# Forward pass of a hybrid transformer with attention, state-space and expert blocks

A Trainium2 kernel in Tile, and a series of changes to it. Each change is traced through the code, then its result is given.

The residual stream stays in SBUF as `xT`, eight 128-row tiles of 256 tokens, and each block normalises it, runs its projections and adds the result back through `resid` or `resid_c`. Most weights come in by DMA on the sync queue into `raw` or `more` tiles and are split into `whi` and `wlo`; TensorE multiplies them with split activations in three products that accumulate in PSUM tags `acc` and `s`, while `sm` and `po` serve other results. ScalarE applies activations and copies, and VectorE does elementwise work and the residual additions. Each `self.load` calls `filler`, which writes one queued `ada_steps` step between the weight loads, and `fin` turns eight finished steps into one set of modulation columns. Tracked accesses to each tile give the waits between engines, and each tag hands out its slots in the order of first writes.

## The inputs

The reference program's inputs, by name, type and shape:

~~~text
x: float32 [1, 256, 1024]
c: float32 [1, 1024]
positions: int32 [1, 256]
ada_w: float32 [2, 1024, 6144]
ada_b: float32 [2, 6144]
norm_g: float32 [2, 2, 1024]
mla_w_in: float32 [1, 1024, 672]
mla_q_norm: float32 [1, 384]
mla_kv_norm: float32 [1, 256]
mla_w_uq: float32 [1, 384, 1536]
mla_w_ukv: float32 [1, 256, 2048]
mla_w_out: float32 [1, 1024, 1024]
ssm_w_in: float32 [1, 1024, 5152]
ssm_conv_w: float32 [1, 4, 3072]
ssm_conv_b: float32 [1, 3072]
ssm_dt_bias: float32 [1, 32]
ssm_a_log: float32 [1, 32]
ssm_d: float32 [1, 32]
ssm_norm: float32 [1, 2048]
ssm_w_out: float32 [1, 2048, 1024]
ffn_w_gate: float32 [1, 1024, 2816]
ffn_w_up: float32 [1, 1024, 2816]
ffn_w_down: float32 [1, 2816, 1024]
moe_w_router: float32 [1, 1024, 8]
moe_w_gate: float32 [1, 8, 1024, 2816]
moe_w_up: float32 [1, 8, 1024, 2816]
moe_w_down: float32 [1, 8, 2816, 1024]
final_norm: float32 [1024]
ffn1_norm_2: float32 [2, 1024]
ffn1_wg_2: float32 [2, 1024, 2816]
ffn1_wu_2: float32 [2, 1024, 2816]
ffn1_wd_2: float32 [2, 2816, 1024]
mix_norm_2: float32 [2, 1024]
w_in_2: float32 [2, 1024, 4888]
cmpk_pos_2: float32 [2, 32, 64]
cmpk_w1_2: float32 [2, 2048, 128]
cmpk_w2_2: float32 [2, 128, 64]
cmpv_pos_2: float32 [2, 32, 64]
cmpv_w1_2: float32 [2, 2048, 128]
cmpv_w2_2: float32 [2, 128, 64]
w_branch_nsa_2: float32 [2, 512, 1024]
w_branch_moba_2: float32 [2, 512, 1024]
w_out_2: float32 [2, 1024, 1024]
ffn2_norm_2: float32 [2, 1024]
ffn2_wg_2: float32 [2, 1024, 2816]
ffn2_wu_2: float32 [2, 1024, 2816]
ffn2_wd_2: float32 [2, 2816, 1024]
final_norm_2: float32 [1024]
~~~

## The kernel

This version passes the check below. Parts that the changes do not touch are left out, as marked.

~~~python
from contextlib import ExitStack
import numpy as np
import concourse.bass as bass
import concourse.tile as tile
from concourse import mybir
F32 = mybir.dt.float32
F32R = mybir.dt.float32r
BF16 = mybir.dt.bfloat16
I32 = mybir.dt.int32
U32 = mybir.dt.uint32
AF = mybir.ActivationFunctionType
ALU = mybir.AluOpType
AX = mybir.AxisListType
P = 128
T = 256
D = 1024
KT = 8
FT = 22
EPS = 1e-6
NEG = -1e30
GUESS = float(0x5F3759DF - (1 << 22) - (1 << 31))
TINY = 1e-30
NE = 8
_OFF = {}
def _consts():
# ... lines 26 to 43 left out
    put("trig", (r[:, None] > r[None, :]))
    put("iota", np.broadcast_to(r[None, :], (P, P)))
    put("mqk", np.where(r[None, :] <= r[:, None], 0.0, NEG))
    put("msl", np.where(r[:, None] <= r[None, :], 0.0, NEG))
    end = np.arange(15) * 16 + 31
    put("mcmp", np.concatenate([np.where(end[None] <= r[:, None], 0.0, NEG),
                                np.where(end[None] <= (r + P)[:, None], 0.0, NEG)], 1))
    put("cvalid", np.stack([(r >= 31), np.ones(P)], 1))
    inv = (np.float32(10000.0) ** (-np.arange(0, 64, 2, dtype=np.float32) / np.float32(64))).astype(np.float32)
    sgn = np.where((r // 32) % 2 == 0, -1.0, 1.0)[:, None]
# ... lines 54 to 56 left out
    ang = (np.tile(end, 2).astype(np.float32)[None, :] * inv[r % 32][:, None]).astype(np.float32)
# ... lines 58 to 62 left out
_C = _consts()
class K:
    def __init__(self, tc, ins, out, ctx):
        self.tc, self.nc, self.i, self.out = tc, tc.nc, ins, out
        pool = lambda name, bufs, **k: ctx.enter_context(tc.tile_pool(name=name, bufs=bufs, **k))
        self.pc = pool("const", 1)
# ... lines 69 to 72 left out
        self.fill = []
        self.fins = []
        self.lag = 0
        self.frx, self.nfr = None, 0
        self.more, self.nload = None, 0
        self.part = None
        self.pin = False
# ... lines 80 to 82 left out
    def name(self, s):
        self.uid += 1
        return f"{s}_{self.uid}"
    def psum(self, tag, bufs, shape, dt):
        return self.ps.tile(list(shape), dt, tag=tag, bufs=bufs, name=self.name(tag))
    def acc(self, shape=(P, 2, T), dt=F32):
        return self.psum("acc", 2, shape, dt)
    def s(self, shape=(P, 2, T), dt=F32):
        return self.psum("s", 3, shape, dt)
    def sm(self, shape, dt=F32):
        return self.psum("sm", 2, shape, dt)
    def po(self, shape=(P, 2, T), dt=F32):
        return self.psum("po", 1, shape, dt)
    def c(self, name):
        o, n = _OFF[name]
        return self.cst[:, o : o + n]
    def raw(self):
        self.nload += 1
        if self.more and self.nload % 9 < 4:
            return self.more.tile([P, 2048], F32, tag="more", bufs=4, name=self.name("more"))
        return self.pw.tile([P, 2048], F32, tag="raw", bufs=self.nraw, name=self.name("raw"))
    def parts(self, n, shape=None):
        r = []
        for s, b in (("whi", self.nhi), ("wlo", self.nlo)):
            t = self.pw.tile([P, 1024], F32R, tag=s, bufs=b, name=self.name(s))[:, :n]
# ... lines 108 to 112 left out
    def split(self, src):
        nc = self.nc
        nk, shape = src.shape[1], list(src.shape[2:])
        n = int(np.prod(shape))
        hs, ls = [], []
        step = max(1, 1024 // n)
        for k0 in range(0, nk, step):
            m = min(step, nk - k0)
            hi, lo = self.parts(m * n, [m] + shape)
            i = nc.scalar.copy(hi, src[:, k0 : k0 + m])
            if self.pin:
                self.tc.keep_in_program_order(i)
            nc.vector.tensor_sub(lo, src[:, k0 : k0 + m], hi)
            hs += [hi[:, k] for k in range(m)]
            ls += [lo[:, k] for k in range(m)]
        return hs, ls
    def load(self, w, k0, nk, n0, n, raw=None):
        self.filler()
        r = self.raw()[:, : nk * n].rearrange("p (k n) -> p k n", k=nk)
        self.nc.sync.dma_start(r, w[k0 * P : (k0 + nk) * P, n0 : n0 + n].rearrange("(k p) n -> p k n", p=P))
        return r
    def wtiles(self, w, kt, n0, n, first=()):
        k0 = 0
        while k0 < kt:
            nk = min(2048 // n, kt - k0)
            for k, (hi, lo) in enumerate(zip(*self.split(first.pop(0) if first else self.load(w, k0, nk, n0, n)))):
                yield k0 + k, hi, lo
            k0 += nk
    def mm3(self, out, whi, wlo, xhi, xlo, first, last):
        mm = self.nc.tensor.matmul
        mm(out, whi, xhi, start=first, stop=False, skip_group_check=True)
        mm(out, whi, xlo, start=False, stop=False, skip_group_check=True)
        mm(out, wlo, xhi, start=False, stop=last, skip_group_check=True)
    def gemm(self, w, kt, n0, n, x, s=False):
        a = (self.s if s else self.acc)()
        for _ in self.gemm_steps(w, kt, n0, n, x, a):
            pass
        return a
# ... lines 151 to 157 left out
    def rstd(self, *groups, bcast=True, fold=0, gap=0):
        s = self.stats(*groups, fold=fold)
        for _ in range(gap):
            self.fin()
        return self.rstd_tail(s, bcast)
    def stats(self, *groups, fold=0):
# ... lines 164 to 166 left out
        s = self.pn.tile([P, 4, n, 2], F32, tag="ms", bufs=2, name=self.name("ms"))
# ... lines 168 to 182 left out
    def fold(self, sqs, n):
# ... lines 184 to 189 left out
        return [a[:, :1], b][: 1 + (n < 2)] if n else sqs
    def sums(self, ms, sqs, first):
        sqs = [sq[:, j] for sq in sqs for j in range(sq.shape[1])]
        for sq in sqs:
# ... lines 194 to 197 left out
    def square(self, x, part=None, new="sq"):
        o = self.pn.tile([P, 2, T], F32, tag=new, bufs=2 if new == "sq" else 1, name=self.name(new))[:, : x.shape[1]]
# ... lines 200 to 218 left out
    def spread(self, r):
        dg = self.pn.tile([P, 2, P], F32, tag="dg", bufs=2, name=self.name("dg"))
# ... lines 221 to 225 left out
    def norm(self, xs, d, g, hi, lo, shift=None, src=None, gap=0):
        nc = self.nc
        rb = self.rstd((src or xs, d), fold=1 if d == D else 2, gap=gap)
        self.norm_apply(rb, xs, range(len(xs)), g, hi, lo, shift)
    def norm_apply(self, rb, xs, ks, g, hi, lo, shift=None):
        nc = self.nc
        for k in ks:
            x = xs[k]
            u = self.pn.tile([P, T], F32, tag="u", bufs=3, name=self.name("u"))
# ... lines 235 to 243 left out
    def hilo(self, pool, n):
        return tuple([t[:, k] for k in range(n)] for t in self.hilo_t(pool, (P, n, T)))
# ... lines 246 to 251 left out
    def hilo_t(self, pool, shape):
        return tuple(pool.tile(list(shape), F32R, name=self.name("hl"), tag=self.name("hl")) for _ in range(2))
    def slot(self, pool, dt=F32, tag="g4", bufs=None):
        return pool.tile([P, 4, T], dt, tag=tag, bufs=bufs or self.nslot, name=self.name(tag))
# ... lines 256 to 261 left out
    def setup(self, p):
        nc, i, pc = self.nc, self.i, self.pc
        self.cst = pc.tile([P, _C.shape[1]], F32, name="cst")
        self.ident = self.c("ident")
        o = _OFF["tri"][0]
        ct = pc.tile([8, P], F32, name="ct")
# ... lines 268 to 272 left out
        self.ones = pc.tile([P, P], F32, name="ones")
# ... lines 274 to 279 left out
        self.cond = pc.tile([P, 8], F32, name="cond")
        nc.scalar.activation(self.cond, pt, AF.Silu)
        s = self.pn.tile([P, 4, 1, 2], F32, tag="ms", bufs=2, name=self.name("ms"))
        sq = p.tile([P, D], F32, tag="qT", bufs=3, name="sq0")
# ... lines 284 to 286 left out
        self.xT = pc.tile([P, KT, T], F32, name="xT")
# ... lines 288 to 298 left out
        self.modc = [pc.tile([P, 48], F32, name=f"mod{l}") for l in range(2)]
        self.gs = [pc.tile([P, 2, 8], F32, name=f"gs{l}") for l in range(2)]
        return s
    def setup2(self):
# ... lines 303 to 313 left out
        self.brow = self.pc.tile([P, 2, 32], F32, name="brow")
        d2 = self.pc.tile([2, 16], F32, name="d2")
# ... lines 316 to 321 left out
        self.dcol = self.pc.tile([P, 16], F32, name="dcol")
        nc.vector.tensor_copy(self.dcol, pd)
        self.rows([("conv_w", v("ssm_conv_w", "a w (k p) -> (a w k) p"), 96)], "c", nc.sync, raw[:, 256 : 384])
        self.wr = self.pc.tile([P, 8, 8], F32, name="wr")
        nc.sync.dma_start(self.wr, i["moe_w_router"][0].rearrange("(k p) e -> p k e", p=P))
    def rows(self, entries, tag, dma=None, t=None):
        nc, pc = self.nc, self.pc
        n = sum(r for _, _, r in entries)
        if t is None:
            t = self.pn.tile([P, T], F32, tag="u", bufs=3, name=f"rows{tag}")[:, :P]
# ... lines 332 to 337 left out
        ctile = pc.tile([P, n], F32, name=f"cols{tag}")
# ... lines 339 to 343 left out
    def ada_first(self, b):
        nc = self.nc
        w = self.i["ada_w"][0, :, :2048].rearrange("(k p) (s n) -> p k s n", p=P, s=2)
        pr = self.s([P, 512])
        for k0 in (0, 4):
            r = self.raw().rearrange("p (k n) -> p k n", k=4)
            for s in range(2):
                last = nc.sync.dma_start(r[:, :, s * 256 : s * 256 + 256], w[:, k0 : k0 + 4, s, b * 256 : (b + 1) * 256])
            self.cond_mm(pr, [r[:, k] for k in range(4)], k0)
        pm = self.cond_sum(pr)
        s2 = slice(2 * b, 2 * b + 2)
        m = self.modc[0][:, :16].rearrange("p (s k) -> p s k", s=2)[:, :, s2]
        ab = self.cols["ada_b"][:, :16].rearrange("p (s k) -> p s k", s=2)[:, :, s2]
        nc.vector.tensor_add(m, pm.rearrange("p (s k) -> p s k", s=2), ab)
        nc.vector.scalar_tensor_tensor(self.gs[0][:, 0, s2], m[:, 1], 1.0, self.cols["norm_g"][:, s2], ALU.add, ALU.mult)
        return last
    def cond_mm(self, pr, rs, k0):
        for k, r in enumerate(rs, k0):
            q = 32 * (k % 4)
            self.nc.tensor.matmul(pr[q : q + 32], self.cond[:, k : k + 1].broadcast_to([P, 32]), r, start=k < 4, stop=k >= 4,
                                  skip_group_check=True)
    def cond_sum(self, pr):
        row = self.pn.tile([P, 2, T], F32, tag="sq", bufs=2, name=self.name("row")).rearrange("p a b -> p (a b)")
        self.nc.scalar.copy(row, pr)
        pm = self.po([P, 4])
        for j in range(4):
            self.nc.tensor.matmul(pm[:, j : j + 1], row[:, j * P : (j + 1) * P], self.c("sel4"), start=True, stop=True)
        return pm
    def ada_steps(self, l, j):
        nc = self.nc
        st = {}
        def step(k):
            def f():
                self.nfr += 1
                if self.frx and self.nfr % 3 == 0:
                    r = self.frx.tile([P, D], F32, tag="frx", bufs=1, name=self.name("frx"))
                else:
                    r = self.pa.tile([P, D], F32, tag="fr", bufs=2, name=self.name("fr"))
                nc.sync.dma_start(r, self.i["ada_w"][l, k * P : (k + 1) * P, j * D : (j + 1) * D])
                if k == 0:
                    st["a"] = self.pa.tile([P, D], F32, tag="ada", bufs=2, name=self.name("ada"))
                a, c = st["a"], self.cond[:, k : k + 1]
                if k == 0:
                    nc.scalar.mul(a, r, c)
                else:
                    nc.vector.scalar_tensor_tensor(a, r, c, a, ALU.mult, ALU.add)
            return f
        def fin():
            pm = self.sm([P, 8])
            with self.tc.issue_after(self.wide.ins):
                for q in range(8):
                    nc.tensor.matmul(pm[:, q : q + 1], st["a"][:, q * P : (q + 1) * P], self.ones[:, :1], start=True, stop=True)
            m = self.mod(l, j)
            nc.vector.tensor_add(m, pm, self.cols["ada_b"][:, l * 48 + j * 8 : l * 48 + j * 8 + 8])
            if j % 3 == 1:
                ng = self.cols["norm_g"][:, l * 16 + (j // 3) * 8 : l * 16 + (j // 3) * 8 + 8]
                nc.vector.scalar_tensor_tensor(self.gs[l][:, j // 3], m, 1.0, ng, ALU.add, ALU.mult)
        return [step(k) for k in range(8)], fin
    def fillers(self, jobs):
        for s, fin in jobs:
            self.fill += s
            self.fins.append((len(self.fill), fin))
    def filler(self, n=1):
        for _ in range(n):
            if self.fill:
                self.fill.pop(0)()
            self.fins = [(k - 1, f) for k, f in self.fins]
            if self.lag and self.fins and self.fins[0][0] < -self.lag and len(self.fins) != self.held:
                self.fins.pop(0)[1]()
    def fin(self):
        k, f = self.fins.pop(0)
        self.filler(k)
        f()
    def flush(self):
        while self.fins:
            self.fin()
    def mod(self, l, j):
        return self.modc[l][:, j * 8 : (j + 1) * 8]
    def xtiles(self):
        return [self.xT[:, k] for k in range(KT)]
    def xpairs(self):
        return [self.xT[:, k : k + 2] for k in range(0, KT, 2)]
    def xnorm(self, h, g, shift=None, gap=0):
        self.norm(self.xtiles(), D, g, h[0], h[1], shift, self.xpairs(), gap)
        return h
    def xlate(self, g, first=None, p=None):
        nc = self.nc
        h = self.h2
        if first is not None:
            gg = self.p2.tile([P, KT], F32, tag="gg", bufs=1, name="gg")
            nc.vector.tensor_mul(gg, g, first)
            g = gg
        for k, x in enumerate(self.xtiles()):
            nc.scalar.mul(h[0][k], x, g[:, k : k + 1])
            nc.vector.scalar_tensor_tensor(h[1][k], x, g[:, k : k + 1], h[0][k], ALU.mult, ALU.subtract)
        rb = self.p2.tile([P, T], F32, tag="rb", bufs=1, name=self.name("rb"))
        if first is None:
            nc.vector.tensor_copy(rb, self.rstd((self.xpairs(), D), fold=2))
            return h, rb, self.rtok[:, 0]
        sqs = []
        for j, x in enumerate(self.xpairs()):
            if j:
                o = self.pn.tile([P, 2, T], F32, tag="sq", bufs=2, name=self.name("sq"))
            else:
                o = p.tile([P, 2, T], F32, name="part2")
            for b in range(2):
                k = 2 * j + b
                nc.scalar.activation(o[:, b], x[:, b], AF.Square, scale=first[:, k : k + 1])
            if j in (1, 2):
                nc.vector.tensor_add(sqs[0], sqs[0], o)
            else:
                sqs.append(o)
        s = p.tile([P, 7, 2], F32, name="s7")
        h1, h2, r, y1, y2, w, m = (s[:, j] for j in range(7))
        ms = self.sm([P, 2, 2])
        self.sums(ms[:, 0], self.fold([self.part, self.square(self.xpairs()[3])], 1), True)
        self.sums(ms[:, 1], self.fold(sqs, 1), False)
        self.part = None
        nc.vector.tensor_scalar(h1, ms[:, 0], 0.5 / D, 0.5 * EPS, ALU.mult, ALU.add)
        self.newton(h1, r, y1, w)
        nc.vector.scalar_tensor_tensor(m, ms[:, 1], 0.5 / D, y1, ALU.mult, ALU.mult)
        nc.vector.tensor_mul(m, m, y1)
        nc.vector.tensor_scalar_add(h2, m, 0.5 * EPS)
        self.newton(h2, r, y2, w)
        nc.vector.tensor_mul(y2, y2, y1)
        nc.vector.tensor_copy(rb, self.spread(y2))
        def update():
            r1 = self.spread(y1)
            for k, x in enumerate(self.xtiles()):
                nc.vector.scalar_tensor_tensor(x, x, first[:, k : k + 1], r1, ALU.mult, ALU.mult)
        return h, rb, update
    def resid(self, a, n0, g, last=True):
        for j in range(2):
            k = n0 // P + j
            x = self.xT[:, k]
            self.nc.vector.scalar_tensor_tensor(x, a[:, j], g[:, k : k + 1], x, ALU.mult, ALU.add)
        if last:
            self.resid_sq(n0)
    def resid_c(self, a, n0, s):
        k = n0 // P
        x = self.xT[:, k : k + 2]
        self.nc.vector.scalar_tensor_tensor(x, a, s, x, ALU.mult, ALU.add)
        self.resid_sq(n0)
    def resid_sq(self, n0):
        if n0 < 768:
            self.part = self.square(self.xT[:, n0 // P : n0 // P + 2], self.part, "sq" if n0 else "part")
    def swiglu(self, g, shift, wg, wu, wd, out, late=False, first=None):
        nc = self.nc
        with ExitStack() as c:
            p = c.enter_context(self.tc.tile_pool(name=self.name("ff"), bufs=1, reuse_waits="tile"))
            if late:
                h, rb, update = self.xlate(g, first, p)
                rb = rb[:, None, :].broadcast_to([P, 2, T])
            else:
                h = self.xnorm(self.hilo(p, KT), g, shift, 2)
                self.held = 4
            ft = self.hilo_t(p, (P, FT, T))
            f = tuple([t[:, k] for k in range(FT)] for t in ft)
            for j in range(11):
                if late and first is not None and j == 2:
                    update()
                a = self.gemm(wg, KT, j * 256, 256, h)
                b = self.gemm(wu, KT, j * 256, 256, h, s=True)
                s = p.tile([P, 2, T], F32, tag="s", bufs=2, name=self.name("s"))
                if late:
                    nc.vector.tensor_mul(s, a, rb)
                    nc.scalar.activation(s, s, AF.Silu)
                    nc.vector.tensor_mul(s, s, rb)
                else:
                    nc.scalar.activation(s, a, AF.Silu)
                m = p.tile([P, 2, T], F32, tag="m", bufs=2, name=self.name("m"))
                nc.vector.tensor_mul(m, s, b)
                fh, fl = (t[:, 2 * j : 2 * j + 2] for t in ft)
                nc.scalar.copy(fh, m)
                nc.vector.tensor_sub(fl, m, fh)
            for n0 in range(0, D, 256):
                out(self.gemm(wd, FT, n0, 256, f), n0)
    def rope1(self, tq, tk, p):
        nc = self.nc
        t, t2 = (p.tile([P, 4, T], F32, tag="qT", bufs=3, name=self.name("rope")) for _ in range(2))
        a, n, r, q = (t[:, j] for j in range(4))
        pi, ni = (t2[:, j].bitcast(I32) for j in range(2))
        nc.gpsimd.dma_start(pi, self.i["positions"].broadcast_to([P, T]))
        f = self.c("rope1")
        v = nc.vector
        v.tensor_copy(a, pi)
        v.tensor_scalar_mul(a, a, f[:, 0:1])
        v.tensor_scalar_mul(n, a, float(np.float32(1 / (2 * np.pi))))
        v.tensor_copy(ni, n)
        v.tensor_copy(n, ni)
        rest, parts = 2 * np.pi, []
        for _ in range(3):
            m, e = np.frexp(rest)
            c = float(np.ldexp(np.floor(np.ldexp(m, 8)), int(e) - 8))
            parts.append(c)
            rest -= c
        parts.append(float(np.float32(rest)))
        for c in parts:
            v.scalar_tensor_tensor(a, n, -c, a, ALU.mult, ALU.add)
        v.tensor_scalar(a, a, f[:, 1:2], f[:, 2:3], ALU.mult, ALU.add)
        tp = float(np.float32(2 * np.pi))
        pi_ = float(np.float32(np.pi))
        v.tensor_scalar(r, a, pi_, -tp, ALU.is_gt, ALU.mult)
        v.tensor_scalar(q, a, -pi_, tp, ALU.is_lt, ALU.mult)
        v.tensor_add(r, r, q)
        v.tensor_add(a, a, r)
        v.tensor_scalar(a, a, pi_, -pi_, ALU.min, ALU.max)
        nc.scalar.activation(tq, a, AF.Sin)
        v.memset(tq[:64], 1.0)
        v.tensor_copy(tk, tq[64:])
    def mla(self):
# ... lines 555 to 557 left out
        with ExitStack() as c:
            p = c.enter_context(self.tc.tile_pool(name="mla", bufs=1))
            rb = self.rstd_tail(self.setup(p))
            self.frx = p
            tq = p.tile([P, T], F32, name="tq")
            tk = p.tile([64, T], F32, name="tk")
            kTa = p.tile([P, 16, T], F32, name="kTa")
            vs = p.tile([P, 2, 16, 64], F32, name="vs")
            rbk = p.tile([P, T], F32, name="rbk")
            kr = p.tile([P, 2, T], F32, name="kr")
# ... lines 568 to 573 left out
            def block(b):
                if not a:
                    a.extend([self.acc(), self.acc(), self.s()])
                self.norm_apply(rb, self.xtiles(), (2 * b, 2 * b + 1), self.gs[0][:, 0], h[0], h[1], self.mod(0, 0))
                ks = (2 * b, 2 * b + 1)
                for k, u in [(k, u) for k in ks for u in range(3)] if b < 3 else [(k, u) for u in range(3) for k in ks]:
                        hi, lo = ((parts[b][q][k % 2][:, u * 256 : u * 256 + 256] if u < 2 else parts["c", k // 4][q][k % 4])
                                  for q in range(2))
                        for j in range(2):
                            m = 64 if u == 2 and j == 1 else P
                            s = slice(j * P, j * P + m)
                            self.mm3(a[u][:m, j], hi[:, s], lo[:, s], h[0][k], h[1][k], k == 0 and j == 0, k == 7)
            def wa(b):
                nc.sync.dma_start(ra[:, 2 * b : 2 * b + 2], w[2 * b * P : (2 * b + 2) * P, :512].rearrange("(k p) n -> p k n", p=P))
# ... lines 588 to 603 left out
            block(2)
            with self.tc.issue_after(last.ins):
                wa(3)
            parts[3] = self.split(ra[:, 6:8])
            block(3)
            self.fillers([self.ada_steps(0, j) for j in (2, 3, 4)])
            with self.tc.issue_after(last.ins):
                self.filler(4)
            def keys_w(u):
                r = self.load(i["mla_w_ukv"][0], 0, 2, u * 1024, 1024)
                hi, lo = self.split(r.rearrange("p k (h s e) -> p k s h e", s=2, e=64))
                return ([t.rearrange("p s h e -> p s (h e)") for t in ts] for ts in (hi, lo))
            def keys(u, hl=None):
                hi, lo = hl or keys_w(u)
                for q in range(2):
                    a = self.acc()
                    for k in range(2):
                        for j in range(2):
                            s = slice((q * 2 + j) * P, (q * 2 + j + 1) * P)
                            self.mm3(a[:, j], hi[k][:, 0, s], lo[k][:, 0, s], ckv[0][k], ckv[1][k],
                                     k == 0 and j == 0, k == 1)
                    h0 = u * 8 + q * 4
                    for b in range(2):
                        r = slice(b * 64, b * 64 + 64)
                        v.tensor_mul(kTa[:64, h0 + b : h0 + 4 : 2], a[r], rbk[r, None, :].broadcast_to([64, 2, T]))
                for t in range(2):
                    a = self.s((P, 512))
                    ts = slice(t * P, t * P + P)
                    for k in range(2):
                        mm(a, ckv[0][k][:, ts], hi[k][:, 1], start=k == 0, stop=False)
# ... lines 634 to 636 left out
            def queries_r(u):
# ... lines 638 to 641 left out
                nc.vector.tensor_copy(r[:, :, :, 96:112], r[:, :, :, 80:96])
                nc.scalar.copy(r[:, :, :, 112:128], r[:, :, :, 64:80])
                return r
            def queries(u, hl=None):
                hi, lo = hl or self.split(queries_r(u))
                qT = p.tile([P, 4, T], F32, tag="qT", bufs=3, name=self.name("qT"))
# ... lines 648 to 658 left out
            def latent(hl, g, xs):
                h, l = hl
                for k, x in xs:
                    nc.scalar.mul(h[k], x, g[:, k : k + 1])
                    v.scalar_tensor_tensor(l[k], x, g[:, k : k + 1], h[k], ALU.mult, ALU.subtract)
# ... lines 664 to 682 left out
            idb = p.tile([P, P], BF16, name="idb1")
            v.tensor_copy(idb, self.ident)
            um = p.tile([P, 64], BF16, name="um")
# ... lines 686 to 723 left out
    def softmax(self, p, s, segs, scale, gates=None):
# ... lines 725 to 729 left out
        st = p.tile([P, 3, n], F32, tag=f"st{n}", bufs=4, name=self.name("st"))
# ... lines 731 to 735 left out
        pe = p.tile([P, self.wpe], F32, tag="pe", bufs=self.npe, name=self.name("pe"))[:, :w]
# ... lines 737 to 751 left out
        pt = p.tile([P, self.wpe], F32, tag="pt", bufs=4, name=self.name("pt"))[:, :w]
# ... lines 753 to 755 left out
    def mamba(self):
# ... lines 757 to 760 left out
        with ExitStack() as c:
            p = c.enter_context(self.tc.tile_pool(name="ssm", bufs=1))
# ... lines 763 to 777 left out
            bc = p.tile([P, 8, T], F32, name="bc")
# ... lines 779 to 785 left out
            df = p.tile([32, T], F32, name="df")
# ... lines 787 to 791 left out
            dtt = p.tile([P, 8, 2, 32], F32, name="dtt")
# ... lines 793 to 813 left out
            rb = p.tile([P, 3, 32], F32, name="rb")
# ... lines 815 to 819 left out
            r3 = p.tile([96, 3, P], BF16, name="r3")
            rt = p.tile([32, 3, P], F32, name="rt")
# ... lines 822 to 824 left out
            rm = p.tile([32, 3, P], BF16, name="rm")
# ... lines 826 to 828 left out
            sel = p.tile([96, 32], BF16, name="sel")
            for b in range(3):
                v.tensor_copy(sel[b * 32 : b * 32 + 32], self.ident[:32, :32])
            idb = p.tile([P, P], BF16, name="idb")
            v.tensor_copy(idb, self.ident)
            msl = p.tile([P, P], BF16, name="msl")
# ... lines 835 to 838 left out
            for g in range(4):
# ... lines 840 to 842 left out
                t = p.tile([P, 3 * P], F32, name=f"cb{g}")
# ... lines 844 to 857 left out
            def tokens(g):
                xd = p.tile([P, 2, 8, 64], F32, tag="xd", bufs=2, name=self.name("xd"))
# ... lines 860 to 866 left out
            def heads(g, xd):
                for j in range(4):
                    if j % 2 == 0:
                        py = self.po()
                    for b in range(2):
# ... lines 872 to 876 left out
                        de = p.tile([P, 3, P], F32, tag="de", bufs=2, name=self.name("de"))
                        for q3 in range(3):
                            nc.scalar.activation(de[:, q3], pe[:, q3], AF.Exp, bias=rb[:, q3, hd : hd + 1])
                        m = p.tile([P, 3 * P], F32, tag="m", bufs=4, name=self.name("m"))
# ... lines 881 to 927 left out
    def route_shift(self):
# ... lines 929 to 932 left out
        self.sw = self.pc.tile([P, 8], F32, name="sw")
        self.nc.vector.tensor_copy(self.sw, ps)
    def route_x(self, k):
        g = self.gs[1][:, 1]
        self.nc.scalar.mul(self.hf[:, k], self.xT[:, k], g[:, k : k + 1])
        self.nc.vector.tensor_scalar_mul(self.hf[:, k + 1], self.xT[:, k + 1], g[:, k + 1 : k + 2])
    def moe(self):
# ... lines 940 to 942 left out
        with ExitStack() as c:
            p = c.enter_context(tc.tile_pool(name="moe", bufs=1, reuse_waits="tile"))
# ... lines 945 to 947 left out
            rt = p.tile([P, 12, 2, 8], F32, name="rt")
            lg, mx, ixf, oh, gates, pos, tmp = (rt[:, j] for j in range(7))
            with tc.tile_pool(name="moe_r", bufs=1) as q:
# ... lines 951 to 954 left out
                def logits(ks):
                    for k in ks:
                        for t in range(2):
                            mm(pl[:, t], hf[:, k, t * P : (t + 1) * P], wr[:, k], start=k == 0 and t == 0, stop=k == 7,
                               skip_group_check=True)
# ... lines 960 to 968 left out
                ones, tris = (q.tile([P, P], BF16, name=self.name("rb")) for _ in range(2))
# ... lines 970 to 975 left out
                ix = q.tile([P, 2, 8], U32, name="ix")
# ... lines 977 to 984 left out
                sel = q.tile([P, 2, 8], BF16, name="sel")
# ... lines 986 to 998 left out
                mc = q.tile([P, 1], F32, name="mc")
                mi = p.tile([P, 1], I32, name="mi")
                pin(v.scalar_tensor_tensor(pos, sel, -1000.0, pp[:, :2], ALU.mult, ALU.add))
                g = p.tile([P, 2, 2, P], F32R, tag="g", bufs=1, name=self.name("g"))
# ... lines 1003 to 1008 left out
                sc = q.tile([P, 4, 2], F32, name="sc")
# ... lines 1010 to 1018 left out
            with tc.tile_pool(name="moe_e", bufs=1, reuse_waits="tile") as q:
                self.moe_main(p, q, ht, pos, gates, first, 0, split, g)
            n = nc.values_load(mi[0:1, 0:1], min_val=0, max_val=T)
            with tc.If(n > P):
                with tc.tile_pool(name="moe_o", bufs=1) as q:
                    self.moe_rest(q, ht, pos, gates)
            with tc.tile_pool(name="moe_f", bufs=1, reuse_waits="tile") as q:
                self.moe_main(p, q, ht, pos, gates, [], split, NE)
            self.more = None
    def onehot(self, g, pos, e, base, pin=lambda i: i):
        for t in range(2):
            pin(self.nc.vector.tensor_scalar(g[:, t], self.c("iota"), base - 1000.0, pos[:, t, e : e + 1], ALU.add, ALU.is_equal))
    def rowwise(self, q, g, gates, e, dt):
        nc = self.nc
        v, mm = nc.vector, nc.tensor.matmul
        gt = q.tile([P, T], dt, tag="gt", bufs=3, name=self.name("gt"))
# ... lines 1035 to 1041 left out
        gr = q.tile([P, 1], F32, tag="gr", bufs=3, name=self.name("gr"))
        v.tensor_copy(gr, ps[:, T : T + 1])
        return gt, gr
    def moe_main(self, p, q, ht, pos, gates, first, e0, e1, g0=None):
# ... lines 1046 to 1048 left out
        def gather(e):
            if e:
                g = p.tile([P, 2, 2, P], F32R, tag="g", bufs=1, name=self.name("g"))
                for b in range(2):
                    self.onehot(g[:, :, b], pos, e + b, 0)
            else:
                g = g0
            xh, xl = (q.tile([P, KT, 2 * P], F32R, tag=s, bufs=1, name=self.name(s)) for s in ("xh", "xl"))
            for k2 in range(0, KT, 2):
                if k2 % 4 == 0:
                    pxs = [self.s() for _ in range(2)]
                    for b in range(2):
                        for k in range(4):
                            kk = slice((k2 + k) * P, (k2 + k + 1) * P)
                            for t in range(2):
                                mm(pxs[k // 2][:, k % 2], ht[b][:, t, kk], g[:, t], start=k % 2 == 0 and b == 0 and t == 0,
                                   stop=b == 1 and t == 1, skip_group_check=True)
                px = pxs[k2 // 2 % 2]
                for k in range(2):
                    s = self.mod(1, 3)[:, k2 + k : k2 + k + 1]
                    nc.scalar.activation(xh[:, k2 + k], px[:, k], AF.Identity, bias=s)
                    v.scalar_tensor_tensor(xl[:, k2 + k], px[:, k], s, xh[:, k2 + k], ALU.add, ALU.subtract)
            return g, [(xh[:, :, b * P : b * P + P], xl[:, :, b * P : b * P + P]) for b in range(2)]
        nc.scalar.activation(q.tile([1, 1], F32, name="tab"), self.ones[:1, :1], AF.Silu)
        g, rows = gather(e0)
        back = []
        for e in range(e0, e1):
            xh, xl = rows.pop(0)
            fh, fl = [], []
            for j in range(6):
                n = min(512, FT * P - j * 512)
                nb = n // P
                ab = []
                for w in (wg, wu):
                    a = self.acc([P, n])
                    for k, hi, lo in self.wtiles(w[e], KT, j * 512, n, first):
                        mm(a, xh[:, k], hi, start=k == 0, stop=False, skip_group_check=True)
                        mm(a, xh[:, k], lo, start=False, stop=False, skip_group_check=True)
                        mm(a, xl[:, k], hi, start=False, stop=k == 7, skip_group_check=True)
                    ab.append(a)
                s = q.tile([P, 512], F32, tag="s", bufs=2, name=self.name("s"))[:, :n]
                nc.scalar.activation(s, ab[0], AF.Silu)
                v.tensor_mul(s, s, ab[1])
                pt = self.sm([P, nb, P])
                for b in range(nb):
                    nc.tensor.transpose(pt[:, b], s[:, b * P : (b + 1) * P], self.ident)
                if rows and j == 1:
                    back = [self.rowwise(q, g[:, :, b], gates, e + b, F32R) for b in range(2)]
                f = [q.tile([P, 4, P], F32R, tag=t, bufs=6, name=self.name(t))[:, :nb] for t in ("fh", "fl")]
                nc.scalar.copy(f[0], pt)
                v.tensor_sub(f[1], pt, f[0])
                fh += [f[0][:, b] for b in range(nb)]
                fl += [f[1][:, b] for b in range(nb)]
            if not rows and e + 1 < e1:
                g, rows = gather(e + 1)
            gt, gr = back.pop(0)
            for n0 in range(0, D, 512):
                a = self.acc([P, 512])
                for k, hi, lo in self.wtiles(wd[e], FT, n0, 512):
                    mm(a, fh[k], hi, start=k == 0, stop=False, skip_group_check=True)
                    mm(a, fh[k], lo, start=False, stop=False, skip_group_check=True)
                    mm(a, fl[k], hi, start=False, stop=k == FT - 1, skip_group_check=True)
                yh, yl = (q.tile([P, 512], F32R, tag=t, bufs=1, name=self.name(t)) for t in ("yh", "yl"))
                nc.scalar.activation(yh, a, AF.Identity, scale=gr)
                v.scalar_tensor_tensor(yl, a, gr, yh, ALU.mult, ALU.subtract)
                for n1 in (0, 256):
                    po = self.s([P, 2, T])
                    for b in range(2):
                        s = slice(n1 + b * P, n1 + (b + 1) * P)
                        mm(po[:, b], yh[:, s], gt, start=b == 0, stop=False, skip_group_check=True)
                        mm(po[:, b], yl[:, s], gt, start=False, stop=True, skip_group_check=True)
                    self.resid(po, n0 + n1, self.mod(1, 5), e == NE - 1)
    def moe_rest(self, q, ht, pos, gates):
        nc, i = self.nc, self.i
        v, mm = nc.vector, nc.tensor.matmul
        wg, wu, wd = i["moe_w_gate"][0], i["moe_w_up"][0], i["moe_w_down"][0]
        hf = [a.bitcast(F32) for a in ht]
        def load(w, k0, nk, n0):
            r = q.tile([P, 8, 256], F32, tag="raw", bufs=2, name=self.name("oraw"))[:, :nk]
            nc.gpsimd.dma_start(r, w[k0 * P : (k0 + nk) * P, n0 : n0 + 256].rearrange("(k p) n -> p k n", p=P))
            return r
        for e in range(NE):
            g = q.tile([P, 2, P], F32, tag="g", bufs=1, name=self.name("g"))
            self.onehot(g, pos, e, P)
            gt, gr = self.rowwise(q, g, gates, e, F32)
            x = q.tile([P, KT, P], F32, tag="x", bufs=1, name=self.name("x"))
            for k4 in range(2):
                px = self.s([P, 4, P])
                for k in range(4):
                    kk = slice((k4 * 4 + k) * P, (k4 * 4 + k + 1) * P)
                    for b in range(2):
                        for t in range(2):
                            mm(px[:, k], hf[b][:, t, kk], g[:, t], start=k == 0 and b == 0 and t == 0,
                               stop=b == 1 and t == 1, skip_group_check=True)
                for k in range(4):
                    kk = k4 * 4 + k
                    v.tensor_scalar_add(x[:, kk], px[:, k], self.mod(1, 3)[:, kk : kk + 1])
            f = q.tile([P, FT, P], F32, tag="f", bufs=1, name=self.name("f"))
            for j in range(11):
                a = self.acc()
                for b, w in enumerate((wg, wu)):
                    r = load(w[e], 0, 8, j * 256)
                    for k in range(8):
                        mm(a[:, b], x[:, k], r[:, k], start=b == 0 and k == 0, stop=k == 7, skip_group_check=True)
                s = q.tile([P, T], F32, tag="s", bufs=1, name=self.name("s"))
                nc.scalar.activation(s, a[:, 0], AF.Silu)
                v.tensor_mul(s, s, a[:, 1])
                pt = self.sm([P, 2, P])
                for b in range(2):
                    nc.tensor.transpose(pt[:, b], s[:, b * P : (b + 1) * P], self.ident)
                v.tensor_copy(f[:, 2 * j : 2 * j + 2], pt)
            for n0 in range(0, D, 256):
                a = self.acc()[:, 0]
                for k0 in range(0, FT, 8):
                    nk = min(8, FT - k0)
                    r = load(wd[e], k0, nk, n0)
                    for k in range(nk):
                        mm(a, f[:, k0 + k], r[:, k], start=k0 + k == 0, stop=k0 + k == FT - 1, skip_group_check=True)
                y = q.tile([P, 256], F32, tag="y", bufs=1, name=self.name("y"))
                v.tensor_scalar_mul(y, a, gr)
                po = self.s([P, 2, T])
                for b in range(2):
                    mm(po[:, b], y[:, b * P : (b + 1) * P], gt, start=True, stop=True, skip_group_check=True)
                self.resid(po, n0, self.mod(1, 5), False)
    def rope2(self, p, a):
        nc, v = self.nc, self.nc.vector
        t = lambda s: p.tile([P, 2, T], F32, tag="tmp", bufs=4, name=self.name(s))
# ... lines 1176 to 1193 left out
    def mixer(self, l):
# ... lines 1195 to 1199 left out
        with ExitStack() as c:
            p = c.enter_context(self.tc.tile_pool(name=self.name("mix"), bufs=1))
            h, rb, rtk = self.xlate(self.cols["nm"][:, l * 8 : l * 8 + 8])
            self.rope = {}
            for n in ("cos2", "sin2"):
                self.rope[n] = p.tile([P, T], F32, name=n)
                v.tensor_mul(self.rope[n], self.c(n), rb)
            idb = p.tile([P, P], BF16, name="idb2")
            v.tensor_copy(idb, self.ident)
            mq = p.tile([P, P + 30], BF16, name="mq")
# ... lines 1210 to 1219 left out
            kd = [p.tile([P, 528], F32, name=f"kd{g}") for g in range(2)]
            vsw = p.tile([P, 2, 2, P], F32, name="vsw")
# ... lines 1222 to 1231 left out
            vcb = p.tile([P, 2, 2, 64], F32, name="vcb")
            nc.gpsimd.memset(vcb, 0.0)
            w2 = p.tile([P, 2, T], F32, tag="tmp", bufs=4, name="w2").rearrange("p a b -> p (a b)")[:, :384]
# ... lines 1235 to 1237 left out
            def compress():
                hid = []
                for b, nm in enumerate(("cmpk_w1_2", "cmpv_w1_2")):
# ... lines 1241 to 1244 left out
                    bs = p.tile([P, 1], F32, tag="bs", bufs=2, name=self.name("bs"))
                    v.tensor_copy(bs, ph[:, 30:31])
                    hd = p.tile([P, 30 + 30 * b], F32, tag="hid" + "kv"[b], bufs=1, name=self.name("hid"))
# ... lines 1248 to 1258 left out
                tc_ = p.tile([P, 2, 30], F32, name="kcb")
# ... lines 1260 to 1295 left out
            sg = p.tile([24, T], F32, name="sg")
# ... lines 1297 to 1302 left out
            gt = p.tile([P, 8, 6], F32, name="gt")
# ... lines 1304 to 1323 left out
            qa = heads(0)
            def outs(po, ts, j):
                o = [t[:, j : j + 2] for t in ts]
                nc.scalar.copy(o[0], po)
                v.tensor_sub(o[1], po, o[0])
# ... lines 1329 to 1347 left out
            for j in range(4):
# ... lines 1349 to 1356 left out
                if j % 2:
                    outs(po, ob, j - 1)
            oa = [self.slot(p, F32R, "oa", 2) for _ in range(2)]
            for j in range(4):
                if j % 2 == 0:
                    po = self.po()
                g = j // 2
                vh = slice(g * 64, g * 64 + 64)
                for br in (1, 0):
                    av = []
                    segs = ((0, P), (P, 384)) if br else ((0, P), (P, 384), (384, 399), (399, 414))
                    ss = scores(qa[:, j], kd[g][:, br * T : br * T + T], None if br else kd[g][:, 512:527])
                    for b, s in enumerate(ss):
                        g0 = 0 if br else 2
                        pt = self.softmax(p, s, segs, scale, gt[:, 2 * j + b, g0 : g0 + len(segs)])
                        o = po[halves[b], j % 2]
                        pr = [(o, vsw[:, 0, br, vh], pt[:, :T], br == 1, False),
                             (o[:, P:], vsw[:, 1, br, vh], pt[:, T:384], False, False)]
                        for t in range(0 if br else 2):
                            pr.append((o[:, t * P : t * P + P], vcb[:, t, g], pt[:, 384:], False, t == 1))
                        av.append(pr)
                    self.side_by_side(*av)
                if j % 2:
                    outs(po, oa, j - 1)
            sgm = []
            for b in range(2):
                for j2 in range(2):
                    t = self.slot(p, tag="sgm", bufs=4)
                    for j in range(2):
                        nc.scalar.copy(t[:, 2 * j : 2 * j + 2], self.gemm(w, KT, 2840 + b * D + j2 * 512 + j * 256, 256, h))
                    sgm.append(t)
            for t in sgm:
                nc.vector.tensor_mul(t, t, rb[:, None, :].broadcast_to([P, 4, T]))
                nc.scalar.activation(t, t, AF.Sigmoid)
            og = [tuple([t[:, k] for k in range(4)] for t in o) for o in (oa, ob)]
            m = [[self.slot(p, F32R, "qk", 4) for _ in range(2)] for _ in range(2)]
            for n in range(4):
                t2 = []
                for b, nm in enumerate(("w_branch_nsa_2", "w_branch_moba_2")):
                    a = self.gemm(i[nm][l], 4, n * 256, 256, og[b], s=b == 1)
                    t = p.tile([P, 2, T], F32, tag="tmp", bufs=4, name=self.name("br"))
# ... lines 1398 to 1400 left out
                mh, ml = (m[b][n // 2][:, (n % 2) * 2 : (n % 2) * 2 + 2] for b in range(2))
                nc.scalar.copy(mh, t2[0])
                v.tensor_sub(ml, t2[0], mh)
            mx = tuple([m[b][k // 4][:, k % 4] for k in range(KT)] for b in range(2))
            for n0 in range(0, D, 256):
                self.resid_c(self.gemm(i["w_out_2"][l], KT, n0, 256, mx), n0, 1.0)
    def second(self, l):
        i = self.i
        g = lambda n: self.cols[n][:, l * 8 : l * 8 + 8]
        half = lambda a, n0: self.resid_c(a, n0, 0.5)
        self.swiglu(g("n1"), None, i["ffn1_wg_2"][l], i["ffn1_wu_2"][l], i["ffn1_wd_2"][l], half, True,
                    None if l else self.cols["fin1"])
        self.mixer(l)
        self.swiglu(g("n2"), None, i["ffn2_wg_2"][l], i["ffn2_wu_2"][l], i["ffn2_wd_2"][l], half, True)
    def finish(self, g):
        nc = self.nc
        with ExitStack() as c:
            p = c.enter_context(self.tc.tile_pool(name="fin", bufs=1, reuse_waits="tile"))
            o = p.tile([P, 2, D], F32, name="o")
            pt = [[(self.s if t else self.acc)((P, 4, P)) for t in range(2)] for _ in range(2)]
            for k in range(KT):
                u = p.tile([P, T], F32, tag="fu", bufs=3, name=self.name("fu"))
# ... lines 1423 to 1435 left out
def _body(tc, ins, out):
    with ExitStack() as ctx:
        k = K(tc, ins, out, ctx)
        i = ins
        with tc.tile_pool(name="ada", bufs=1) as k.pa:
# ... lines 1441 to 1447 left out
        k.p2 = ctx.enter_context(tc.tile_pool(name="h2", bufs=1, reuse_waits="tile"))
# ... lines 1449 to 1452 left out
_INS = [
# ... lines 1454 to 1460 left out
def kernel(**inputs):
# ... lines 1462 to 1465 left out
    for name in _INS + ["consts"]:
        a = np.ascontiguousarray(_C if name == "consts" else inputs[name])
        arrays[f"in_{name}_dram"] = a
        ins[name] = nc.dram_tensor(f"in_{name}_dram", a.shape, mybir.dt.from_np(a.dtype), kind="ExternalInput").ap()
    out = nc.dram_tensor("out_0_dram", (1, T, D), F32, kind="ExternalOutput").ap()
# ... lines 1471 to 1475 left out
~~~

## The check

Each version is built for the chip and then run in the instruction-level simulator with its race detector on. The run must end, and the outputs must be finite and agree with the reference within bounds. A version can fail by a data race (a PSUM bank conflict among them), a semaphore race, a deadlock, NaN or inf, wrong values, a read of memory that it has not written, or a refusal by the build. The simulator fills memory that was never written with NaN and refuses most reads of bytes that still belong to an earlier tile. Tile gives a tile its slot at its first write; tiles of one tag take their slots in the order in which the code first writes them, while other ready work may be reordered; a deadlock over slots is found when the kernel is built.

## Change 1, to the kernel above

This one passes the check and is taken as given; a later change starts from it.

~~~diff
--- before.py
+++ after.py
@@ -73,7 +73,7 @@
         self.fill = []
         self.fins = []
         self.lag = 0
-        self.frx, self.nfr = None, 0
+        self.frx, self.frxn, self.nfr = None, 1, 0
         self.more, self.nload = None, 0
         self.part = None
         self.pin = False
@@ -369,17 +369,28 @@
         for j in range(4):
             self.nc.tensor.matmul(pm[:, j : j + 1], row[:, j * P : (j + 1) * P], self.c("sel4"), start=True, stop=True)
         return pm
-    def ada_steps(self, l, j):
+    def ada_steps(self, l, j, pe=False):
         nc = self.nc
         st = {}
         def step(k):
             def f():
                 self.nfr += 1
-                if self.frx and self.nfr % 3 == 0:
-                    r = self.frx.tile([P, D], F32, tag="frx", bufs=1, name=self.name("frx"))
+                if self.frx and self.nfr % (2 + self.frxn) >= 2:
+                    r = self.frx.tile([P, D], F32, tag="frx", bufs=self.frxn, name=self.name("frx"))
                 else:
                     r = self.pa.tile([P, D], F32, tag="fr", bufs=2, name=self.name("fr"))
                 nc.sync.dma_start(r, self.i["ada_w"][l, k * P : (k + 1) * P, j * D : (j + 1) * D])
+                if pe:
+                    pr = self.s([P, 256])
+                    for q in range(4):
+                        nc.tensor.matmul(pr[32 * q : 32 * q + 32], self.cond[:, k : k + 1].broadcast_to([P, 32]),
+                                         r[:, q * 256 : q * 256 + 256], start=True, stop=True, skip_group_check=True)
+                    if k == 0:
+                        st["a"] = self.pa.tile([P, D], F32, tag="ada", bufs=2, name=self.name("ada"))[:, :256]
+                        nc.scalar.copy(st["a"], pr)
+                    else:
+                        nc.vector.tensor_add(st["a"], st["a"], pr)
+                    return
                 if k == 0:
                     st["a"] = self.pa.tile([P, D], F32, tag="ada", bufs=2, name=self.name("ada"))
                 a, c = st["a"], self.cond[:, k : k + 1]
@@ -392,7 +403,8 @@
             pm = self.sm([P, 8])
             with self.tc.issue_after(self.wide.ins):
                 for q in range(8):
-                    nc.tensor.matmul(pm[:, q : q + 1], st["a"][:, q * P : (q + 1) * P], self.ones[:, :1], start=True, stop=True)
+                    a, b = (q % 2, self.ident[:, 16 * (q - q % 2) : 16 * (q - q % 2) + 1]) if pe else (q, self.ones[:, :1])
+                    nc.tensor.matmul(pm[:, q : q + 1], st["a"][:, a * P : (a + 1) * P], b, start=True, stop=True)
             m = self.mod(l, j)
             nc.vector.tensor_add(m, pm, self.cols["ada_b"][:, l * 48 + j * 8 : l * 48 + j * 8 + 8])
             if j % 3 == 1:
@@ -495,18 +507,22 @@
                 h, rb, update = self.xlate(g, first, p)
                 rb = rb[:, None, :].broadcast_to([P, 2, T])
             else:
+                self.frx, self.frxn = p, 2
                 h = self.xnorm(self.hilo(p, KT), g, shift, 2)
                 self.held = 4
             ft = self.hilo_t(p, (P, FT, T))
             f = tuple([t[:, k] for k in range(FT)] for t in ft)
             for j in range(11):
-                if late and first is not None and j == 2:
-                    update()
+                if not late:
+                    self.filler(j % 2)
                 a = self.gemm(wg, KT, j * 256, 256, h)
                 b = self.gemm(wu, KT, j * 256, 256, h, s=True)
                 s = p.tile([P, 2, T], F32, tag="s", bufs=2, name=self.name("s"))
                 if late:
-                    nc.vector.tensor_mul(s, a, rb)
+                    i = nc.vector.tensor_mul(s, a, rb)
+                    if first is not None and j == 2:
+                        with self.tc.issue_after(i.ins):
+                            update()
                     nc.scalar.activation(s, s, AF.Silu)
                     nc.vector.tensor_mul(s, s, rb)
                 else:
@@ -518,6 +534,7 @@
                 nc.vector.tensor_sub(fl, m, fh)
             for n0 in range(0, D, 256):
                 out(self.gemm(wd, FT, n0, 256, f), n0)
+            self.frx = None
     def rope1(self, tq, tk, p):
         nc = self.nc
         t, t2 = (p.tile([P, 4, T], F32, tag="qT", bufs=3, name=self.name("rope")) for _ in range(2))
@@ -606,7 +623,7 @@
                 wa(3)
             parts[3] = self.split(ra[:, 6:8])
             block(3)
-            self.fillers([self.ada_steps(0, j) for j in (2, 3, 4)])
+            self.fillers([self.ada_steps(0, j, True) for j in (2, 3, 4)])
             with self.tc.issue_after(last.ins):
                 self.filler(4)
             def keys_w(u):
@@ -1102,16 +1119,16 @@
             if not rows and e + 1 < e1:
                 g, rows = gather(e + 1)
             gt, gr = back.pop(0)
-            for n0 in range(0, D, 512):
-                a = self.acc([P, 512])
-                for k, hi, lo in self.wtiles(wd[e], FT, n0, 512):
+            for n0, n in ((0, 512), (512, 512)) if e < NE - 1 else ((0, 512), (512, 256), (768, 256)):
+                a = self.acc([P, n])
+                for k, hi, lo in self.wtiles(wd[e], FT, n0, n):
                     mm(a, fh[k], hi, start=k == 0, stop=False, skip_group_check=True)
                     mm(a, fh[k], lo, start=False, stop=False, skip_group_check=True)
                     mm(a, fl[k], hi, start=False, stop=k == FT - 1, skip_group_check=True)
-                yh, yl = (q.tile([P, 512], F32R, tag=t, bufs=1, name=self.name(t)) for t in ("yh", "yl"))
+                yh, yl = (q.tile([P, 512], F32R, tag=t, bufs=1, name=self.name(t))[:, :n] for t in ("yh", "yl"))
                 nc.scalar.activation(yh, a, AF.Identity, scale=gr)
                 v.scalar_tensor_tensor(yl, a, gr, yh, ALU.mult, ALU.subtract)
-                for n1 in (0, 256):
+                for n1 in range(0, n, 256):
                     po = self.s([P, 2, T])
                     for b in range(2):
                         s = slice(n1 + b * P, n1 + (b + 1) * P)
~~~

## Change 2, on top of change 1

This one passes the check and is taken as given; a later change starts from it.

~~~diff
--- before.py
+++ after.py
@@ -515,14 +515,13 @@
             for j in range(11):
                 if not late:
                     self.filler(j % 2)
+                if late and first is not None and j == 2:
+                    update()
                 a = self.gemm(wg, KT, j * 256, 256, h)
                 b = self.gemm(wu, KT, j * 256, 256, h, s=True)
                 s = p.tile([P, 2, T], F32, tag="s", bufs=2, name=self.name("s"))
                 if late:
-                    i = nc.vector.tensor_mul(s, a, rb)
-                    if first is not None and j == 2:
-                        with self.tc.issue_after(i.ins):
-                            update()
+                    nc.vector.tensor_mul(s, a, rb)
                     nc.scalar.activation(s, s, AF.Silu)
                     nc.vector.tensor_mul(s, s, rb)
                 else:
@@ -1119,16 +1118,16 @@
             if not rows and e + 1 < e1:
                 g, rows = gather(e + 1)
             gt, gr = back.pop(0)
-            for n0, n in ((0, 512), (512, 512)) if e < NE - 1 else ((0, 512), (512, 256), (768, 256)):
-                a = self.acc([P, n])
-                for k, hi, lo in self.wtiles(wd[e], FT, n0, n):
+            for n0 in range(0, D, 512):
+                a = self.acc([P, 512])
+                for k, hi, lo in self.wtiles(wd[e], FT, n0, 512):
                     mm(a, fh[k], hi, start=k == 0, stop=False, skip_group_check=True)
                     mm(a, fh[k], lo, start=False, stop=False, skip_group_check=True)
                     mm(a, fl[k], hi, start=False, stop=k == FT - 1, skip_group_check=True)
-                yh, yl = (q.tile([P, 512], F32R, tag=t, bufs=1, name=self.name(t))[:, :n] for t in ("yh", "yl"))
+                yh, yl = (q.tile([P, 512], F32R, tag=t, bufs=1, name=self.name(t)) for t in ("yh", "yl"))
                 nc.scalar.activation(yh, a, AF.Identity, scale=gr)
                 v.scalar_tensor_tensor(yl, a, gr, yh, ALU.mult, ALU.subtract)
-                for n1 in range(0, n, 256):
+                for n1 in (0, 256):
                     po = self.s([P, 2, T])
                     for b in range(2):
                         s = slice(n1 + b * P, n1 + (b + 1) * P)
~~~

## Change 3, on top of change 2

~~~diff
--- before.py
+++ after.py
@@ -73,7 +73,7 @@
         self.fill = []
         self.fins = []
         self.lag = 0
-        self.frx, self.frxn, self.nfr = None, 1, 0
+        self.frx, self.nfr = None, 0
         self.more, self.nload = None, 0
         self.part = None
         self.pin = False
@@ -375,8 +375,8 @@
         def step(k):
             def f():
                 self.nfr += 1
-                if self.frx and self.nfr % (2 + self.frxn) >= 2:
-                    r = self.frx.tile([P, D], F32, tag="frx", bufs=self.frxn, name=self.name("frx"))
+                if self.frx and self.nfr % 3 == 0:
+                    r = self.frx.tile([P, D], F32, tag="frx", bufs=1, name=self.name("frx"))
                 else:
                     r = self.pa.tile([P, D], F32, tag="fr", bufs=2, name=self.name("fr"))
                 nc.sync.dma_start(r, self.i["ada_w"][l, k * P : (k + 1) * P, j * D : (j + 1) * D])
@@ -513,8 +513,6 @@
             ft = self.hilo_t(p, (P, FT, T))
             f = tuple([t[:, k] for k in range(FT)] for t in ft)
             for j in range(11):
-                if not late:
-                    self.filler(j % 2)
                 if late and first is not None and j == 2:
                     update()
                 a = self.gemm(wg, KT, j * 256, 256, h)
@@ -622,7 +620,7 @@
                 wa(3)
             parts[3] = self.split(ra[:, 6:8])
             block(3)
-            self.fillers([self.ada_steps(0, j, True) for j in (2, 3, 4)])
+            self.fillers([self.ada_steps(0, j) for j in (2, 3, 4)])
             with self.tc.issue_after(last.ins):
                 self.filler(4)
             def keys_w(u):
~~~

The change returns `frx` to one buffer taken every third step, drops the extra `filler` call in `swiglu`, and queues the `ada_steps` jobs in `mla` without the TensorE path. Two things are to be checked: whether every `ada_steps` job still runs its steps and `fin` before its modulation columns are read, and whether each `frx` tile in the `mla` and `swiglu` pools is released before the next needs its slot.

`fillers` stores each `fin` with `len(self.fill)` after its eight steps, and every pass of `filler` lowers that count by one. `fin()` first runs `self.filler(k)`, which writes whatever steps are still missing, and then calls `f()`. Dropping `self.filler(j % 2)` therefore only moves steps, and any `fin` that `lag` sets off, to a later place. In the early `swiglu`, `xnorm` with `gap` 2 runs two `fin` calls before `norm_apply` reads `g` and `shift`. With `pe` false, the steps accumulate a full `[P, D]` tile and `fin` sums its partitions with `self.ones[:, :1]`, so producer and consumer take the same form.

Each `r` has one reader, `nc.scalar.mul` or `scalar_tensor_tensor`, written in the same `f()` as its DMA. One step in three uses the single `frx` buffer, and the other two use the two `fr` buffers. Beside its own DMA, a reader waits only for the step before it or for an `ada` slot; `fin` frees that slot and takes only `sm`. `swiglu` sets `self.frx` to its own pool before `xnorm` and clears it before the pool closes, so each `frx` tile is released ahead of the next.

Verdict: it passes the check.

Result: the version passed the check.

## Change 4, to the kernel above

~~~diff
--- before.py
+++ after.py
@@ -1102,22 +1102,21 @@
             if not rows and e + 1 < e1:
                 g, rows = gather(e + 1)
             gt, gr = back.pop(0)
-            for n0 in range(0, D, 512):
-                a = self.acc([P, 512])
-                for k, hi, lo in self.wtiles(wd[e], FT, n0, 512):
+            for n0 in range(0, D, 256):
+                a = self.acc()[:, 0]
+                for k, hi, lo in self.wtiles(wd[e], FT, n0, 256):
                     mm(a, fh[k], hi, start=k == 0, stop=False, skip_group_check=True)
                     mm(a, fh[k], lo, start=False, stop=False, skip_group_check=True)
                     mm(a, fl[k], hi, start=False, stop=k == FT - 1, skip_group_check=True)
-                yh, yl = (q.tile([P, 512], F32R, tag=t, bufs=1, name=self.name(t)) for t in ("yh", "yl"))
+                yh, yl = (q.tile([P, 256], F32R, tag=t, bufs=2, name=self.name(t)) for t in ("yh", "yl"))
                 nc.scalar.activation(yh, a, AF.Identity, scale=gr)
                 v.scalar_tensor_tensor(yl, a, gr, yh, ALU.mult, ALU.subtract)
-                for n1 in (0, 256):
-                    po = self.s([P, 2, T])
-                    for b in range(2):
-                        s = slice(n1 + b * P, n1 + (b + 1) * P)
-                        mm(po[:, b], yh[:, s], gt, start=b == 0, stop=False, skip_group_check=True)
-                        mm(po[:, b], yl[:, s], gt, start=False, stop=True, skip_group_check=True)
-                    self.resid(po, n0 + n1, self.mod(1, 5), e == NE - 1)
+                po = self.s([P, 2, T])
+                for b in range(2):
+                    s = slice(b * P, (b + 1) * P)
+                    mm(po[:, b], yh[:, s], gt, start=b == 0, stop=False, skip_group_check=True)
+                    mm(po[:, b], yl[:, s], gt, start=False, stop=True, skip_group_check=True)
+                self.resid(po, n0, self.mod(1, 5), e == NE - 1)
     def moe_rest(self, q, ht, pos, gates):
         nc, i = self.nc, self.i
         v, mm = nc.vector, nc.tensor.matmul
@@ -1386,7 +1385,7 @@
                         nc.scalar.copy(t[:, 2 * j : 2 * j + 2], self.gemm(w, KT, 2840 + b * D + j2 * 512 + j * 256, 256, h))
                     sgm.append(t)
             for t in sgm:
-                nc.vector.tensor_mul(t, t, rb[:, None, :].broadcast_to([P, 4, T]))
+                nc.gpsimd.tensor_mul(t, t, rb[:, None, :].broadcast_to([P, 4, T]))
                 nc.scalar.activation(t, t, AF.Sigmoid)
             og = [tuple([t[:, k] for k in range(4)] for t in o) for o in (oa, ob)]
             m = [[self.slot(p, F32R, "qk", 4) for _ in range(2)] for _ in range(2)]
~~~

The change runs the `moe_main` down projection in 256-column blocks with double-buffered `yh` and `yl`, and moves the multiplication of the `sgm` tiles by `rb` to GpSimd. Two things are to be checked: whether the `acc`, `whi`, `wlo` and `s` tiles of the four blocks get slots in written order, and whether the GpSimd `tensor_mul` has only SBUF operands and is ordered between the copies and the sigmoid.

With `n` = 256, `wtiles` loads 8, 8 and 6 row tiles per block, at most 2048 columns of a `raw` or `more` tile, and `split` cuts them into parts of at most four row tiles, 1024 columns. The generator yields every `k` of one load before it asks for the next, so no reader of a `whi` or `wlo` tile stands behind a later load. `self.acc()[:, 0]` holds one group from `k == 0` to `k == FT - 1`. `yh` and `yl` keep 2 KiB per tag, now as two buffers. Each `po` from tag `s` clears its bank once, at `b == 0`, and is emptied by `resid`; `n0` = 0, 256, 512, 768 covers all eight tiles of `xT` once. Each slot waits only on work written earlier.

The `sgm` tiles come from `self.slot` on pool `p`, and `rb` comes from `p2`, so both operands are in SBUF; the Trainium skill's PSUM page bars GpSimd from PSUM, which neither operand is in. ScalarE writes `t`, GpSimd rewrites it in place, and ScalarE's `AF.Sigmoid` reads it. These accesses to one tile carry semaphore waits across the engines.

Verdict: it passes the check.

Result: the version passed the check.

## Change 5, to the kernel above

~~~diff
--- before.py
+++ after.py
@@ -1102,16 +1102,16 @@
             if not rows and e + 1 < e1:
                 g, rows = gather(e + 1)
             gt, gr = back.pop(0)
-            for n0 in range(0, D, 512):
-                a = self.acc([P, 512])
-                for k, hi, lo in self.wtiles(wd[e], FT, n0, 512):
+            for n0, n in ((0, 512), (512, 512)) if e < NE - 1 else ((0, 512), (512, 256), (768, 256)):
+                a = self.acc([P, n])
+                for k, hi, lo in self.wtiles(wd[e], FT, n0, n):
                     mm(a, fh[k], hi, start=k == 0, stop=False, skip_group_check=True)
                     mm(a, fh[k], lo, start=False, stop=False, skip_group_check=True)
                     mm(a, fl[k], hi, start=False, stop=k == FT - 1, skip_group_check=True)
-                yh, yl = (q.tile([P, 512], F32R, tag=t, bufs=1, name=self.name(t)) for t in ("yh", "yl"))
+                yh, yl = (q.tile([P, 512], F32R, tag=t, bufs=1, name=self.name(t))[:, :n] for t in ("yh", "yl"))
                 nc.scalar.activation(yh, a, AF.Identity, scale=gr)
                 v.scalar_tensor_tensor(yl, a, gr, yh, ALU.mult, ALU.subtract)
-                for n1 in (0, 256):
+                for n1 in range(0, n, 256):
                     po = self.s([P, 2, T])
                     for b in range(2):
                         s = slice(n1 + b * P, n1 + (b + 1) * P)
~~~

The change splits the second half of the last expert's down projection in `moe_main` into two 256-column blocks, slicing `yh` and `yl` to the block width. Two things are to be checked: whether the `raw`, `more`, `whi`, `wlo` and `acc` tiles of the narrower blocks get slots in written order, and whether the blocks pass every column of `D` to `resid` exactly once at the right offset.

At `n` = 512, `wtiles` takes four row tiles per load, six loads for the 22; at `n` = 256 it takes 8, 8 and 6, three loads. The last expert thus makes 6 + 3 + 3 = 12 loads, as many as two 512-column blocks, each within the 2048 columns of a `raw` or `more` tile. `split` cuts them into parts of at most 1024 columns for `whi` and `wlo`, and the generator yields all parts of a load before it asks for the next. The `acc` tile of a block is emptied into `yh` and `yl`. Their single buffers come free after the previous block's `po` matmuls, which are written earlier. Every slot waits on earlier work only.

The weight slice is `n0 : n0 + n`, and `yh` and `yl` are cut to `n`. For `n` = 512, `n1` is 0 and 256; for `n` = 256 it is 0. `resid` therefore receives offsets 0, 256, 512 and 768, each once, and writes two 128-row tiles per offset. Earlier experts keep two 512-column blocks, and `e == NE - 1` still marks the squares.

Verdict: it passes the check.

Result: the version passed the check.
